# A change to a kernel

A Trainium2 kernel in raw Bass. Each change is traced through the code before it is run; then its result is given, and at the end why.

## The inputs

From the reference program:

~~~python
D_MODEL = 2048
BATCH = 1
SEQ = 512
DEPTH = 2
HEAD_DIM = 128
ROPE_DIM = HEAD_DIM // 4
ROPE_THETA = 500000.0
Q_BLOCK = 128
NSA_HEADS = 6
NSA_KV_HEADS = 2
NSA_GROUP = NSA_HEADS // NSA_KV_HEADS
CMP_LEN = 32
CMP_STRIDE = 16
SLC_LEN = 64
SLC_TOPK = 16
WINDOW = 512
FORCE_BONUS = 1.0e4
GDN_HEADS = 6
GDN_CONV = 4
GDN_CHUNK = 64
SB_HEADS = 4
NSA_W = NSA_HEADS * HEAD_DIM
KV_W = NSA_KV_HEADS * HEAD_DIM
GDN_W = GDN_HEADS * HEAD_DIM
SB_W = SB_HEADS * HEAD_DIM
MIX_W = NSA_W + GDN_W + SB_W
IN_SPLITS = (NSA_W, KV_W, KV_W, KV_W, KV_W, KV_W, KV_W, 3 * NSA_HEADS, NSA_W,
             3 * GDN_W, GDN_HEADS, GDN_HEADS, GDN_W,
             SB_W, SB_W, SB_W, SB_W)
IN_COLS = sum(IN_SPLITS)
DEEPNORM_ALPHA = (2 * DEPTH) ** 0.25
DEEPNORM_BETA = (8 * DEPTH) ** -0.25
LN_EPS = 1e-5
RMS_EPS = 1e-6
NEG_INF = -1e30
kernel_name = 'hybrid_nsa_gdn_stickbreak_trunk'
~~~

The reference program's inputs, by name, type and shape:

~~~text
x: float32 [1, 512, 2048]
c: float32 [1, 2048]
positions: int32 [1, 512]
w_mod: float32 [2, 2048, 6144]
b_mod: float32 [2, 6144]
w_in: float32 [2, 2048, 8222]
w_out: float32 [2, 2048, 2048]
ln_g: float32 [2, 2048]
ln_b: float32 [2, 2048]
cmp_pe_k: float32 [2, 32, 128]
cmp_pe_v: float32 [2, 32, 128]
cmp_w1_k: float32 [2, 4096, 128]
cmp_w2_k: float32 [2, 128, 128]
cmp_w1_v: float32 [2, 4096, 128]
cmp_w2_v: float32 [2, 128, 128]
gdn_conv_w: float32 [2, 4, 2304]
gdn_a_log: float32 [2, 6]
gdn_dt_bias: float32 [2, 6]
gdn_norm_g: float32 [2, 128]
~~~

## The kernel

This version passes the check below. Parts that the changes do not touch are left out, as marked.

~~~python
from contextlib import ExitStack
import numpy as np
import concourse.bass as bass
from concourse import mybir
F32 = mybir.dt.float32
F32R = mybir.dt.float32r
I32 = mybir.dt.int32
ALU = mybir.AluOpType
ACT = mybir.ActivationFunctionType
AX = mybir.AxisListType.X
P = 128
DEPTH, SEQ, DM, HD = 2, 512, 2048, 128
ROPE_HALF, ROPE_THETA = 16, 500000.0
KVH, GROUP, CMP_LEN, CMP_STRIDE = 2, 3, 32, 16
# ... lines 15 to 45 left out
def group_items(has_next):
    items = mixed((0, 1), 0) + [("D", i) for i in range(8)] + mixed(range(2, 8), 0)
    if not has_next:
# ... lines 49 to 103 left out
STREAM = stream_index()
# ... lines 105 to 117 left out
PIECES = ((0, 8), (8, 12), (12, 16))
# ... lines 119 to 129 left out
def layout(l):
    group = len(ORDER_C)
    at, n = {"group": SMALL_HALVES, "group_len": group}, SMALL_HALVES + KVH * group
    at["first"] = n
# ... lines 134 to 186 left out
def build(nc, x, positions, c, b_mod, mod0, small_cols, stream, small, lns, const, out, where, layers=DEPTH):
    x_norm = nc.dram_tensor("x_norm", (TT, P, DM), F32, kind="Internal").ap()
    ctx = ExitStack()
    with ctx:
# ... lines 191 to 198 left out
        acc = sb("acc", [P, DM])
# ... lines 200 to 239 left out
        acc0 = [acc[:, :], arena[:, 16:20, :].rearrange("p a b -> p (a b)")]
# ... lines 241 to 275 left out
        def S(name):
            if name not in semaphores:
                semaphores[name] = ctx.enter_context(nc.semaphore(name))
            return semaphores[name]
# ... lines 280 to 319 left out
        def ended(fill, s):
            return range(sum(fill[:s]) // KT, sum(fill[:s + 1]) // KT)
        def parts(fill, s):
            a, b = sum(fill[:s]), sum(fill[:s + 1])
            spans = [(i, max(a - i * KT, 0), min(b - i * KT, KT)) for i in range(sum(fill) // KT)]
# ... lines 325 to 357 left out
        def _(sp):
# ... lines 359 to 371 left out
            def load_early(j):
# ... lines 373 to 379 left out
                else:
                    pair, quarter = divmod(j - SMALL_LOADS[2], 4)[::-1]
                    first, cols = STREAM[("C", 0, 0, 2 * (pair - 1), 0)] + 1, slice(quarter * SEQ, (quarter + 1) * SEQ)
                    src = stream[first:first + 4].rearrange("(a b) p n -> b p a n", b=2)[0][:, :, cols]
# ... lines 384 to 395 left out
            for l in range(layers):
# ... lines 397 to 431 left out
                for i, key in enumerate(order_lots(l)):
                    load(at["first"] + i, key)
# ... lines 434 to 448 left out
        def _(pe):
# ... lines 450 to 485 left out
            def lot_products(l, h, fill, s):
                for i, k0, k1 in parts(fill, s):
# ... lines 488 to 506 left out
            def reduce_piece(piece):
                first, end = PIECES[piece]
                pe.wait_ge(S("mod_sum"), piece + 1)
                if piece:
                    pe.wait_ge(S("z_ready"), z_at(first - 1))
                for part in range(2):
                    for k in range(first, end):
                        at = part * (end - first) + k - first
# ... lines 515 to 538 left out
            def early_tile(piece, tile, i0=0, i1=None):
                first, end = PIECES[piece]
                j, n = early_load(piece, tile), end - first
# ... lines 542 to 545 left out
                for i in range(i0, i1):
                    k, at = first + i, (0 if piece == 0 else tile % 2 * SEQ) + i * P
# ... lines 548 to 590 left out
            for l in range(layers):
# ... lines 592 to 614 left out
                def group(g):
# ... lines 616 to 701 left out
                    for r in range(GROUP):
# ... lines 703 to 710 left out
                        for s in range(NSA_STEPS):
                            if l < DEPTH - 1 and r == GROUP - 1 and s == NSA_STEPS - 1:
                                reduce_mod(acc, g + (sums_before[l] + 1))
# ... lines 714 to 755 left out
                def front(h, part):
                    F = l * GDN_H + h
                    if part == "norm_k":
                        pe.wait_ge(S("gdn_sq"), F + 1)
                        mm(MB[:, :], ones, A(2), start=True, stop=True).then_inc(S("gdn_norm"), 1)
                    if part == "decay":
                        pe.wait_ge(S("gdn_coef"), F + 1)
                        for t in range(TT):
                            last = tr(SB_[1][:, t * P:(t + 1) * P], coef_h[:, 3, t:t + 1].broadcast_to((P, P)), ident)
                        last.then_inc(S("gdn_gcb"), 1)
# ... lines 766 to 768 left out
                def delta(h, first, last):
# ... lines 770 to 772 left out
                    for s in range(GDN_STEPS):
# ... lines 774 to 784 left out
                        for v in range(len(LEVELS)):
# ... lines 786 to 797 left out
                            if s == 4 + 2 * v:
# ... lines 799 to 804 left out
                                if v == 0 and not first:
# ... lines 806 to 829 left out
                        if REC <= s < GDN_STEPS - 1:
                            i, second = (s - REC) // 2, (s - REC) % 2
                            at = slice(i * P, (i + 1) * P)
                            if not second:
# ... lines 834 to 844 left out
                                if not last:
                                    front(h + 1, (None, "norm_k", "decay", None)[i])
# ... lines 847 to 855 left out
                for part, k, end in (("norm_k", 0, 4), ("decay", 4, 6), (None, 6, KT)):
# ... lines 857 to 861 left out
                    front(0, part)
# ... lines 863 to 908 left out
                def gate(first, end):
                    for n in range(first, end):
                        last = mm(ODD[n][:, :], ones, acc[:, n * SEQ:(n + 1) * SEQ], start=True, stop=True)
# ... lines 912 to 955 left out
        def _(act):
# ... lines 957 to 966 left out
            def copy_ended(l, h, fill, s):
                for i in ended(fill, s):
                    copy_lot(l, h + (1 if i < LOT - 1 else 2), (i + 1) % LOT)
            def start_sums(n, dst, l, part):
                act.wait_ge(S("acc_zero"), n)
# ... lines 972 to 981 left out
            for piece, (first, end) in enumerate(PIECES):
                n = end - first
                act.wait_ge(S("mod_done"), piece + 1)
                fn(h_mod[:, 0, first:end], XB[:, n:2 * n], ACT.Identity, bias=1.0)
                fn(h_mod[:, 1, first:end], XB[:, 0:n], ACT.Copy).then_inc(S("z_ready"), 1)
                for k in range(first, end):
# ... lines 988 to 993 left out
                    if k == LAST_PIECE:
                        start_sums(sums_before[0] + 1, acc[0:1, :], 1, 0)
# ... lines 996 to 999 left out
            for l in range(layers):
# ... lines 1001 to 1040 left out
                if l == DEPTH - 1:
                    start_sums(sums_before[l] + 1, acc[0:1, :], l, 2)
                def group(g):
                    G, early = l * KVH + g, l == 0 and g == 0
                    if l < DEPTH - 1 and not early:
                        start_sums(g + (sums_before[l] + 1), acc[0:1, :], l + 1, g)
# ... lines 1047 to 1140 left out
                def front(h, part):
                    F = l * GDN_H + h
                    if part == "tanh_k":
                        act.wait_ge(S("gdn_conv"), F * 3 + 1)
                        fn(A(2), A(0), ACT.Tanh, scale=0.5).then_inc(S("gdn_tanh"), 1)
                    if part == "tanh_q":
                        act.wait_ge(S("gdn_conv"), F * 3 + 2)
                        fn(A(3), A(7), ACT.Tanh, scale=0.5).then_inc(S("gdn_tanh"), 1)
                    if part == "square_k":
                        act.wait_ge(S("gdn_silu"), F * 2 + 1)
                        fn(A(2), A(0), ACT.Square).then_inc(S("gdn_sq"), 1)
                    if part == "square_q":
                        act.wait_ge(S("gdn_silu"), F * 2 + 2)
                        act.wait_ge(S("y_ready"), after("y_ready", l * 16 + NSA_H + h))
                        fn(A(15), A(7), ACT.Square, scale=HD * RMS_EPS ** 0.5).then_inc(S("gdn_qsq"), 1)
                    if part == "norm_k":
                        act.preload_act_table_set("natural_log_exp_and_others")
                        act.wait_ge(S("gdn_norm"), F + 1)
                        fn(A(2), MB[:, :], ACT.Ln, scale=0.25, bias=tiny[:, 32:33])
                        fn(A(2), A(2), ACT.Exp, scale=-0.5, bias=tiny[:, 34:35]).then_inc(S("gdn_rsqrt"), 1)
                    if part == "decay":
                        act.wait_ge(S("gdn_d"), F + 1)
                        fn(A(5), A(5), ACT.Exp, scale=-1.0).then_inc(S("gdn_decay"), 1)
# ... lines 1164 to 1167 left out
                def delta(h, first, last):
# ... lines 1169 to 1171 left out
                    for s in range(GDN_STEPS):
# ... lines 1173 to 1183 left out
                        for v in range(N_LEVELS):
                            if s == 3 + 2 * v:
# ... lines 1186 to 1190 left out
                                if v == 0:
                                    if not first:
# ... lines 1193 to 1195 left out
                                if v == len(LEVELS) - 1:
# ... lines 1197 to 1199 left out
                                    front(h, "square_q")
                                if v == N_LEVELS - 1 and not last:
                                    front(h + 1, "tanh_k")
                        if s == REC - 1:
# ... lines 1204 to 1206 left out
                            if not last:
                                front(h + 1, "square_k")
                        if REC <= s < GDN_STEPS - 1 and (s - REC) % 2 == 0:
# ... lines 1210 to 1212 left out
                            if not last:
                                if i == 1:
                                    front(h + 1, "tanh_q")
                                front(h + 1, (None, "norm_k", None, "decay")[i])
# ... lines 1217 to 1222 left out
                for part in ("square_k", "norm_k", "decay", "tanh_q"):
                    front(0, part)
                copy_lot(l, 1, 0)
                for h in range(GDN_H):
                    delta(h, h == 0, h == GDN_H - 1)
                    if h == 0 and l < DEPTH - 1:
                        start_sums(sums_before[l] + 3, acc[0:1, :], l, 2)
# ... lines 1230 to 1301 left out
        def _(pool):
# ... lines 1303 to 1349 left out
            def split_items(items, l, kind, n, more=0, first=0):
                done = first
                for p, item in enumerate(items):
                    if item[0] == "C" and p >= first:
# ... lines 1354 to 1356 left out
            for l in range(layers):
# ... lines 1358 to 1370 left out
                split_items(FIRST_TILE, l, "first", n1)
# ... lines 1372 to 1389 left out
        def _(dve):
# ... lines 1391 to 1396 left out
            tt, ts, stt, cp, reduce, reciprocal, bn_stats, bn_aggr, fill, shuffle = map(drained, (
# ... lines 1398 to 1401 left out
            for sums in acc0:
                fill(sums, 0.0).then_inc(S("acc_zero"), 1)
# ... lines 1404 to 1426 left out
            def add_mods(l, g, j, first=0, end=None):
                for m in ORDER_MODS[l][g][j][first:end]:
# ... lines 1429 to 1431 left out
                    sums = acc[:, m % 2 * HALF:(m % 2 + 1) * HALF]
# ... lines 1433 to 1436 left out
            fill(acc[:, :], 0.0).then_inc(S("acc_zero"), 1)
# ... lines 1438 to 1440 left out
            def add_mod(m, items, l, kind, more=0, k_first=0):
                slot, turn = place(l, kind, items.index(("M", m)), more)
                part = acc[:, m % 2 * HALF:(m % 2 + 1) * HALF]
# ... lines 1444 to 1447 left out
            for l in range(layers):
                has_next = l < DEPTH - 1
# ... lines 1450 to 1489 left out
                if not has_next:
                    fill(acc[:, :], 0.0).then_inc(S("acc_zero"), 1)
                def group(g):
                    G, early = l * KVH + g, l == 0 and g == 0
                    if has_next and not early:
                        fill(acc[:, :], 0.0).then_inc(S("acc_zero"), 1)
# ... lines 1496 to 1506 left out
                    first = CMP_LEN - 1
                    cmp_at = slice(first, first + (N_CMP - 1) * CMP_STRIDE + 1, CMP_STRIDE)
# ... lines 1509 to 1538 left out
                    for r in range(GROUP):
                        H = G * GROUP + r
                        for s in range(NSA_STEPS):
# ... lines 1542 to 1559 left out
                            if 1 <= s <= 8:
# ... lines 1561 to 1585 left out
                                if has_next and r == GROUP - 1 and u == 7:
# ... lines 1587 to 1592 left out
                    if has_next:
# ... lines 1594 to 1614 left out
                if not has_next:
                    sync().then_inc(S("mod_sum"), 1)
                def conv(h, src, dst, part, first, end):
                    if first == 0:
                        dve.wait_ge(S("p_copied"), after("p_copied", tile_of_lot(l, h) + src + 1))
                    for k in range(first, end):
                        tap, x_ = conv_h[:, k, part:part + 1], raw[:, src, k:k + SEQ]
                        if k == 0:
                            ts(A(dst), x_, tap, None, M)
                        else:
                            stt(A(dst), x_, tap, A(dst), M, Ad)
                    if end == TAPS:
                        sync().then_inc(S("gdn_conv"), 1)
                        dve.sem_inc(S(f"raw_used{src}"), 1)
                def front(h, part):
                    F = l * GDN_H + h
                    if part == "conv_k0":
                        one_head = slice(h, h + 1)
                        cp(conv_h[:, :, :].rearrange("p t x -> p (t x)"),
                           conv_heads[:, :, one_head].rearrange("p k h -> p (k h)"))
                        conv(h, 0, 0, 1, 0, 2)
                    if part == "coef":
                        one_head = slice(h, h + 1)
                        cp(coef_h[:, :, :], coef[:, :, :, one_head].rearrange("p a t h -> p (a t) h").rearrange(
                            "p (a t) h -> p a (t h)", t=TT)).then_inc(S("gdn_coef"), 1)
                    if part == "conv_k1":
                        conv(h, 0, 0, 1, 2, TAPS)
                    if part == "conv_q0":
                        conv(h, 1, 7, 0, 0, 2)
                    if part == "conv_q1":
                        conv(h, 1, 7, 0, 2, TAPS)
                    if part == "silu_k":
                        dve.wait_ge(S("gdn_tanh"), F * 2 + 1)
                        stt(A(0), A(2), 1.0, A(0), Ad, M).then_inc(S("gdn_silu"), 1)
                    if part == "silu_q":
                        dve.wait_ge(S("gdn_tanh"), F * 2 + 2)
                        stt(A(7), A(3), 1.0, A(7), Ad, M).then_inc(S("gdn_silu"), 1)
                        conv(h, 2, 10, 2, 0, 1)
                    if part == "conv_v":
                        conv(h, 2, 10, 2, 1, TAPS)
                    if part == "key":
                        dve.wait_ge(S("gdn_rsqrt"), F + 1)
                        tt(A(0), A(0), A(2), M).then_inc(S("gdn_k"), 1)
                    if part == "decay":
                        dve.wait_ge(S("gdn_gcb"), F + 1)
                        tt(tiles(A(5)), tiles(SB_[1][:, :]), per_token(3), Su)
                        ts(A(5), A(5), 0.0, None, Mx).then_inc(S("gdn_d"), 1)
                    if part == "weigh":
                        dve.wait_ge(S("gdn_decay"), F + 1)
                        tt(tiles(A(2)), tiles(A(5)), per_token(1), M)
                        tt(tiles(A(17)), tiles(A(5)), over(C("incl").unsqueeze(1), BIG), M)
                def both_squares(h):
                    dve.wait_ge(S("gdn_qsq"), l * GDN_H + h + 1)
                    dve.wait_ge(S("gdn_osq"), l * GDN_H + h + 1)
                    tt(A(13), A(13), A(15), Ad).then_inc(S("gdn_both_sq"), 1)
                def tail(h):
                    dve.wait_ge(S("gdn_ro"), l * GDN_H + h + 1)
                    tt(A(13), OB[:, :], A(15), M)
                    stt(yT[:, h + NSA_H, :], A(13), gnorm, A(19), M, M).then_inc(S("y_ready"), 1)
                def delta(h, first, last):
                    D = l * GDN_H + h
                    def ready(name):
                        dve.wait_ge(S(name), D + 1)
                    def mask(v):
                        return tt(masked[v % 2], lT_n, over(C(f"mergeT{LEVELS[v]}").unsqueeze(1), NARROW), M)\
                            .then_inc(S("gdn_ct"), 1)
                    fill(state[:, :], 0.0)
                    sync().then_inc(S("rec_state"), 1)
                    ready("gdn_kk")
                    tt(A(3), TB[1][:, :], A(2), M).then_inc(S("gdn_lower"), 1)
                    tt(tiles(A(11)), tiles(A(3)), over(C("base_lower").unsqueeze(1), BIG), M)
                    reduce(base_l, A(11).rearrange("p (t b n) -> p t n b", t=TT, n=BASE), AX, Ad)
                    cp(base_x, over(C("base_eye").unsqueeze(1), (P, TT, BASE)))
                    tt(base_x[:, :, 0:1], base_x[:, :, 0:1], base_l[:, :, 0:1], Su)
                    for j in range(1, BASE - 1):
                        n = slice(0, j + 1)
                        shuffle(base_row, base_x, [i // BASE * BASE + j for i in range(32)])
                        tt(base_part[:, :, n], base_row[:, :, n], over(base_l[:, :, j:j + 1], (P, TT, j + 1)), M)
                        tt(base_x[:, :, n], base_x[:, :, n], base_part[:, :, n], Su)
                        if j == BASE // 2:
                            ready("gdn_lT_copied")
                            mask(0)
                    blocks = (P, TT, HALF_C // BASE, BASE)
                    tt(inv_n.rearrange("p t (b n) -> p t b n", n=BASE), over(base_x.unsqueeze(2), blocks),
                       over(C("base_at").rearrange("p (b n) -> p b n", n=BASE).unsqueeze(1), blocks), M)
                    sync().then_inc(S("gdn_T"), 1)
# ... lines 1701 to 1706 stand in the diff
                    tt(inv_n, inv_n, narrow(SB_[0]), Su).then_inc(S("gdn_T"), 1)
                    tt(invT_n, invT_n, narrow(MB), Su).then_inc(S("gdn_T"), 1)
                    ready("gdn_egb")
                    tt(A(6), A(7), A(4), M).then_inc(S("gdn_qh"), 1)
                    if not first:
                        tail(h - 1)
                    ready("gdn_kT")
                    tt(tiles(A(1)), tiles(TB[0][:, :]), per_token(4), M)
                    tt(tiles(A(9)), tiles(TB[0][:, :]), per_token(5), M)
                    dve.wait_ge(S("gdn_TCT"), D * (len(LEVELS) + 2) + 2)
                    tt(inv_n, inv_n, narrow(SB_[0]), Su).then_inc(S("gdn_T"), 1)
                    ready("gdn_vtanh")
                    stt(A(10), A(5), 1.0, A(10), Ad, M).then_inc(S("gdn_v"), 1)
                    if not last:
                        front(h + 1, "conv_k0")
                    dve.wait_ge(S("gdn_TCT"), D * (len(LEVELS) + 2) + 3)
                    for half in range(2):
# ... lines 1724 to 1736 stand in the diff
                    if not last:
                        front(h + 1, "silu_k")
                        front(h + 1, "conv_q0")
                    for i in range(TT):
                        dve.wait_ge(S("rec_kv"), D * 4 + i + 1)
                        end = (i + 1) * P - 1
                        stt(state[:, :], state[:, :], A(4)[:, end:end + 1], TB[i % 2][:, 0:HD], M, Ad)\
                            .then_inc(S("rec_state"), 1)
                        if not last:
                            front(h + 1, ("conv_q1", "silu_q", "conv_v", "key")[i])
                            if i == TT - 1:
                                front(h + 1, "decay")
                                front(h + 1, "weigh")
                    if last:
                        both_squares(h)
                        tail(h)
                for part in ("conv_q0", "decay", "conv_q1", "key", "weigh", "silu_q", "conv_v"):
# ... lines 1754 to 1761 stand in the diff
                def stick(h):
                    last = h == SB_H - 1
                    B = l * SB_H + h
                    for i in range(2):
                        dve.wait_ge(S("p_copied"), after("p_copied", tile_of_lot(l, GDN_H + h) + i + 1))
                        ts(A(i), raw[:, i, TAPS - 1:], (1.0, SCALE)[i], None, M).then_inc(S(f"raw_used{i}"), 1)
                    sync().then_inc(S("sb_qk"), 1)
                    def copy_v():
                        dve.wait_ge(S("sb_vT"), B + 1)
                        cp(A(2), MB[:, :]).then_inc(S("sb_v"), 1)
                        dve.sem_inc(S("raw_used2"), 1)
                    if not last:
                        copy_v()
                    def silu_of_z():
                        dve.wait_ge(S("sb_ztanh"), B + 1)
                        stt(A(3), A(4), 1.0, raw[:, 3, TAPS - 1:], Ad, M).then_inc(S("raw_used3"), 1)
                    if h < SB_H - 2:
                        silu_of_z()
                    for s in range(TT + 1):
                        if last and s == 2:
                            copy_v()
                        if s < TT:
                            if has_next:
                                add_mod(2 * s, ORDER_SB[l][h], l, f"sb_{h}", 0, 4 * h)
                        if s < TT:
                            j, w = TT - 1 - s, (s + 1) * P
                            dve.wait_ge(S("sb_ln"), B * TT + s + 1)
                            stt(A(9 + j)[:, 0:w], SB_[s % 2][:, 0:w], 0.0, A(5 + s % 2)[:, 0:w], Mx, Ad)
                            tt(A(13 + s % 2)[:, 0:w], SB_[s % 2][:, 0:w], A(9 + j)[:, 0:w], Su)\
                                .then_inc(S("lb_ready"), 1)
                            tt(A(9 + j)[:, 0:P], A(9 + j)[:, 0:P], C("past"), M)
                            sync().then_inc(S("spm_ready"), 1)
                        if s >= 1:
                            w = s * P
                            lb = A(13 + (s - 1) % 2)[:, 0:w]
                            dve.wait_ge(S("sb_acc"), B * TT + s)
                            tt(lb, lb, TB[0][:, SEQ - w:], Su).then_inc(S("sb_arg"), 1)
                        if has_next and s < TT:
                            add_mod(2 * s + 1, ORDER_SB[l][h], l, f"sb_{h}", 0, 4 * h)
                            if last and s == TT - 1:
                                dve.sem_inc(S("mod_sum"), 1)
                        if s >= 1:
                            a = A(16 - s % 2)[:, 0:P]
                            dve.wait_ge(S("sb_exp"), after("sb_exp", B * TT + s))
                            tt(a, a, C("past"), M).then_inc(S("sb_a"), 1)
                    if h >= SB_H - 2:
                        silu_of_z()
                    if last:
                        for k in range(6):
                            split_y(k)
                    dve.wait_ge(S("sb_pv"), after("sb_pv", B * TT + TT))
                    at = yT[:, NSA_H + GDN_H + h, :] if isinstance(h, int) else \
                        yT[:, bass.ds(h + (NSA_H + GDN_H), 1), :].rearrange("p a n -> p (a n)")
                    stt(at, OB[:, :], 0.5, A(3), M, M).then_inc(S("y_ready"), 1)
                if has_next:
                    dve.wait_ge(S("bmod_in"), (sums_before[l] + 3) * 16)
                for h in range(SB_H):
                    stick(h)
                for k in range(6, MIX_T):
                    split_y(k)
                for n in range(TT):
                    dve.wait_ge(S("gate_done"), 2 * l + 1 + n // 2)
                    ts(gateb[:, n * SEQ:(n + 1) * SEQ], ODD[n][:, :], 1.0, None, Ad)
                sync().then_inc(S("gate_ready"), 1)
                def put_out(t):
                    if t == 0:
                        dve.wait_ge(S("ln_in"), 16)
                    dve.wait_ge(S("rstd_ready"), l * TT + t + 1)
                    for part in (slice(0, DM),) if t < TT - 1 else (slice(0, HALF), slice(HALF, DM)):
                        x_ = xres[:, t, part]
                        stt(x_, x_, meanvar[:, t, 0:1], ln_gb[:, 0, part], Su, M)
                        stt(x_, x_, tiny[:, 20 + t:21 + t], ln_gb[:, 1, part], M, Ad).then_inc(S("dve_out"), 1)
                for n in range(TT):
                    outs, cols = (bank[2:6], ODD)[n % 2], slice(n * SEQ, (n + 1) * SEQ)
                    dve.wait_ge(S(f"xo_in{n}"), 16 + l * 48)
                    if l:
                        g_, b_ = (raw[:, n % 2 * 2 + a, TAPS - 1:] for a in range(2))
                        for t in range(TT):
                            dve.wait_ge(S("split_ready"), split_of_lot(l, N_LOTS) + n * (KT // 2) + t + 3)
                            tt(xres[:, t, cols], xres[:, t, cols], g_, M)
# ... lines 1842 to 1868 left out
def weight_stream(w_mod, w_in, w1_k, w1_v, w_out):
# ... lines 1870 to 1876 left out
    def part(l, first, items, k_first=0):
        for item in items:
            loads.append(lot_tile(l, first + item[1])[item[2]] if item[0] == "C"
# ... lines 1880 to 1908 left out
    before = [np.roll(v, 1, 0).reshape(DEPTH, KT, P).swapaxes(1, 2) for v in (ln_g, ln_b)]
# ... lines 1910 to 1937 left out
~~~

## The check

Each version is built for the chip and then run in the instruction-level simulator with its race detector on. The run must end, and the outputs must be finite and agree with the reference within bounds. A version can fail by a data race, a semaphore race, a deadlock, NaN or inf, wrong values, a read of memory that it has not written, or a refusal by the build. The simulator fills memory that was never written with NaN and refuses most reads of bytes that still belong to an earlier tile. The race detector takes semaphore waits and drains, with what follows from them, as order. Queue order serves between TensorE's matmuls and transposes, except in the row-tile case below; on another engine it does not order a compute instruction's write after an earlier compute instruction's read, whatever the distance. It also counts as data races, when nothing orders them, two engines on one PSUM bank and 32-partition quadrant, reads included; two matmuls from different row tiles of one tiling mode into one bank and quadrant; and two Pool instructions in which different Q7 cores both read or both write the same 16 partitions, the cores being counted from each operand's start partition. A wait on an engine's compute instruction covers its earlier compute instructions. Most reads of SBUF or PSUM bytes last written under another tensor's name are refused, padding included.

## Change 1, to the kernel above

~~~diff
--- before.py
+++ after.py
@@ -1701,6 +1701,8 @@
                     ready("gdn_qk")
                     tt(A(17), SB_[0][:, :], A(17), M).then_inc(S("gdn_intra"), 1)
                     mask(1)
+                    if first and has_next:
+                        fill(acc[:, :], 0.0).then_inc(S("acc_zero"), 1)
                     if not first:
                         both_squares(h - 1)
                     dve.wait_ge(S("gdn_TCT"), D * (len(LEVELS) + 2) + 1)
@@ -1724,13 +1726,12 @@
                         rows = (TOP, LOW)[half]
                         dve.tensor_copy(own(inv_T, half), narrow(SB_[0])[rows])
                     sync().then_inc(S("gdn_Tt"), 1)
-                    if not last:
-                        front(h + 1, "conv_k1")
                     dve.wait_ge(S("gdn_TCT"), D * (len(LEVELS) + 2) + 4)
                     ts(cross(inv_T), narrow(SB_[0])[TOP], -1.0, None, M).then_inc(S("gdn_Tt"), 1)
                     ready("gdn_vT")
                     tt(tiles(A(8)), tiles(OB[:, :]), per_token(2), M).then_inc(S("gdn_Tt"), 1)
                     if not last:
+                        front(h + 1, "conv_k1")
                         front(h + 1, "coef")
                     ready("gdn_ztanh")
                     stt(A(19), A(18), 1.0, raw[:, 3, TAPS - 1:], Ad, M).then_inc(S("raw_used3"), 1)
@@ -1754,8 +1755,6 @@
                     front(0, part)
                 for h in range(GDN_H):
                     delta(h, h == 0, h == GDN_H - 1)
-                    if h == 0 and has_next:
-                        fill(acc[:, :], 0.0).then_inc(S("acc_zero"), 1)
                 def split_y(k):
                     dve.wait_ge(S("y_hi"), l * MIX_T + k + 1)
                     tt(h_lo[:, k, :], yT[:, k, :], h_hi[:, k, :].bitcast(F32), Su).then_inc(S("y_split"), 1)
~~~

### Trace

1. Hunks.
 - Hunk 1: inside `delta`, after `mask(1)`, a fill of `acc` with an `acc_zero` increment, for `first and has_next`.
 - Hunk 2: `front(h + 1, "conv_k1")` moves from before the `gdn_TCT` +4 wait to after the write of A(8). It touches A(0), `raw[:,0]`, `conv_h`, `gdn_conv` and `raw_used0`.
 - Hunk 3: the old fill after `delta(0)` is removed, with its `acc_zero` increment.

2. How often does the fill run? `delta(h, h == 0, ...)` gives `first` only at h=0, and `has_next` is true only for l=0. The old guard was `h == 0 and has_next`. One increment goes and one comes, and no other `acc_zero` increment lies between the two places in the printed code, so the count waited for by `start_sums(sums_before[l] + 3, ...)` is unchanged.

3. Do older readers of `acc` still finish first? For l=0 the PE reads it in `reduce_mod(acc, g + (sums_before[l] + 1))`, at r=2 and the last step of each group, so the final one is g=1. These precede `delta` in PE program order. The new fill follows `ready("gdn_qk")`, which waits for D+1=1. A wait on that PE instruction covers earlier PE instructions, so the group 1 reads are done. This closes on `ready("gdn_qk")`.

4. Do older writers of `acc` finish first? DVE sums come from `add_mods` in the groups, on the same queue. `stt`, which makes those sums, is in the `map(drained, ...)` list, so same-engine order is explicit. ACT's group-1 `start_sums` put the seed in row 0; its wait lies in omitted lines, but the sums that PE reduced were built on it before `mod_sum`.

5. Does anything write `acc` between the new and the old place? The rest of `delta(0)` writes A tiles, `state`, `inv_*`, and through `front(1, ...)` only `conv_h`, `coef_h` and A tiles. `add_mod` runs only in `stick`. On ACT the next seed call comes after `delta(0)` and waits for `acc_zero`. `gate` on the PE comes much later. Nothing overwrites the zeros, and the seed lands after them.

6. `conv_k1`, data. For head 1 it continues taps 2 to TAPS-1 with A(0) as accumulator. `conv_k0` already wrote A(0) before `gdn_TCT` +3, so any PE reader of the old A(0) had to be done by then. Statements now run ahead of it: `ts(cross(inv_T), ...)` and `tt(tiles(A(8)), tiles(OB[:, :]), per_token(2), M)`. Neither names A(0), raw 0 or `conv_h`. `front(h + 1, "coef")` still follows `per_token(2)`, so the old coefficients are read before replacement.

7. Consumers. ACT `tanh_k` waits `gdn_conv` at F*3+1 and writes A(2) from A(0); `conv_k1` is still the first of the three conv increments of head F. `conv_q1` and the rest of `conv_v` come later, in the recurrence, so the numbering holds. A later A(2) write cannot hit the earlier DVE read `tt(A(3), TB[1][:, :], A(2), M)`.

8. Could the delay close a cycle? DVE now waits for `gdn_TCT` +4 and `gdn_vT` before releasing ACT from `tanh_k`. With counts +1 to +4 per head, `len(LEVELS)+2` is 4, so LEVELS has 2 entries. ACT tests `v == len(LEVELS) - 1` and `v == N_LEVELS - 1` separately, which points to N_LEVELS=3 and the last slot at s=3+4=7. The work at the head of that slot stands before `front(h + 1, "tanh_k")`, so an ACT copy for the cross product would be issued before ACT blocks. Its input follows `gdn_T` +4, which DVE still posts before the moved block.

9. `gdn_vT` needs `gdn_v`, posted by DVE before `conv_k0`; `gdn_vtanh` was already passed there. `gdn_ztanh` is waited for after the new `conv_k1`, so ACT may produce it after `tanh_k`. The exact PE step of `gdn_vT`, and any projection-bank wait ahead of it, are left out; the printed lines show no ACT work after `tanh_k` that it needs.

10. `raw_used0` is posted later. It frees the k slot for head h+2, copied when i=LOT-1=3 ends, the last `i` in `delta(h)`, so it should fall late in the steps. `square_k` at s=REC-1 and DVE `silu_k` both remain after `conv_k1` in DVE order.

11. Weighing: the fill keeps its count and is covered by `ready("gdn_qk")`. The riskiest place is ACT's stall at `tanh_k`, closed as far as printed by ACT's slot work standing ahead of it. A deadlock in unseen PE order is the only residue. The forecast is a pass.

Verdict before the run: it passes the check (chance of passing: 84 in 100).

### Result

The version passed the check. It also gave the right result on a Trainium2 chip.

## Why change 1 passed

A near version deadlocked:

~~~text
DeadlockException: Deadlock detected!
simulate(): machine quiescent with 7 timeline(s) still parked — deadlock:
  Core 0: DVE waits for ACT, ACT waits for DVE.
  Core 0: DVE is stuck at I-21165 (TensorTensor, kernel.py:1393): gdn_lT_copied (Sem239) is 1 and must be >= 2. ACT I-14647 (Activation, kernel.py:958) would add 1, but comes 8 instructions after I-14637, where ACT is stuck; 10 more instructions would add to it.
  Core 0: ACT is stuck at I-14637 (DMACopy, kernel.py:974): acc_zero (Sem219) is 4 and must be >= 5. DVE I-21211 (Memset, kernel.py:1393) would add 1, but comes 45 instructions after I-21165, where DVE is stuck; 1 more instruction would add to it.
[cut]
~~~

From that version to this one:

~~~diff
--- before.py
+++ after.py
@@ -1702,5 +1702,5 @@
                     tt(A(17), SB_[0][:, :], A(17), M).then_inc(S("gdn_intra"), 1)
                     mask(1)
-                    if h == 1 and has_next:
+                    if first and has_next:
                         fill(acc[:, :], 0.0).then_inc(S("acc_zero"), 1)
                     if not first:
~~~

The risky place is the moved `fill(acc[:, :], 0.0).then_inc(S("acc_zero"), 1)`. ACT runs `start_sums(sums_before[l] + 3, acc[0:1, :], l, 2)` after `delta(0)` and before `delta(1)`, and that call opens with `act.wait_ge(S("acc_zero"), n)`. From the code, two starting fills, one more, and the fill of group 1 give 4; this fill gives the 5 that ACT awaits.

With `if first and has_next:` the fill is issued in DVE's `delta(0)`, before DVE needs anything of head 1's delta. The near version put it under `h == 1`. The message shows DVE parked in `delta(1)`: `gdn_lT_copied` is 1 and must be 2, which is `ready("gdn_lT_copied")` with D = 1, ahead of the fill. The ACT instruction that would add it stands 8 instructions behind a DMACopy waiting for `acc_zero` at 5, and the Memset stands 45 behind DVE's wait. The guard `first` removes that cycle.

The early clear is also safe for data. `ready("gdn_qk")` stands before it, and a wait on PE work covers the earlier `reduce_mod(acc, ...)` reads, as the check's rules state. The rule that decides the case comes from the code and the message: an increment must not stand behind a wait that needs the waiter's later work.

The trace in hindsight. The forecast was right. Steps 2, 3 and 5 carried it: the count is unchanged, the PE reads are covered, and the seed call follows `delta(0)`. The trace never set out the `acc_zero`/`gdn_lT_copied` cycle that the near version hit, so the main risk was closed only implicitly.

Step 10 is false in "both remain after `conv_k1` in DVE order": `square_k` is an ACT instruction, ordered through `gdn_silu`, which DVE's `silu_k` posts.

Guesses: in step 8 the values of `N_LEVELS` and the ACT copy ahead of `tanh_k`; in step 9 the PE place of `gdn_vT`; in step 10 the value of `LOT`; in step 6 the PE readers of A(0); in step 3, and in the data argument above, that `gdn_qk` is posted by the PE. All rest on left-out lines. The run settles that the moved `conv_k1` closes no cycle.

To carry over. When a fill whose increment another engine awaits is moved between loop trips, check that it is issued before the filling engine's first wait on work that stands behind the other engine's wait, and that older readers of the buffer are covered there.
